# A change to a kernel

A Trainium2 kernel in raw Bass. Each change is traced through the code before it is run; then its result is given, and at the end why.

## The inputs

From the reference program:

~~~python
D_MODEL = 2048
BATCH = 1
SEQ = 256
DEPTH = 2
GRID_W = 64
CTX_LEN = 256
D_MIX = D_MODEL
SGU_WIDTH = D_MIX // 2
SGU_GROUPS = 8
SGU_GROUP_DIM = SGU_WIDTH // SGU_GROUPS
CHUNK = 128
ATTN_WIDTH = D_MIX - SGU_WIDTH
HEAD_DIM = 128
N_Q_HEADS = ATTN_WIDTH // HEAD_DIM
N_KV_HEADS = 2
KV_WIDTH = N_KV_HEADS * HEAD_DIM
Q_BLOCK = 128
ROPE_THETA = 10000.0
EPS = 1e-6
SPLIT_POINTS = (
    SGU_WIDTH,
    2 * SGU_WIDTH,
    3 * SGU_WIDTH,
    3 * SGU_WIDTH + ATTN_WIDTH,
    3 * SGU_WIDTH + ATTN_WIDTH + KV_WIDTH,
    3 * SGU_WIDTH + ATTN_WIDTH + 2 * KV_WIDTH,
)
KV_START = SPLIT_POINTS[3]
KV_END = SPLIT_POINTS[5]
D_IN = SPLIT_POINTS[5] + ATTN_WIDTH
CHUNK_2 = 64
N_EVEN = (DEPTH + 1) // 2
N_ODD = DEPTH // 2
ROPE_THETA_2 = 500000.0
NORM_EPS = 1e-5
A_HEADS = 8
A_HEAD_DIM = 128
A_ROPE_DIM = A_HEAD_DIM // 4
A_NOPE_DIM = A_HEAD_DIM - A_ROPE_DIM
A_V_DIM = 128
A_WIDTH = A_HEADS * A_V_DIM
A_Q_RANK = 512
A_KV_RANK = 256
IDX_HEADS = 16
IDX_DIM = 64
def setup_inputs(seed=0):
    out = dict(first_inputs(seed))
    for name, value in second_inputs(seed + 1).items():
        if name != "x":
            out[name + "_2"] = value
    return out
def setup_inputs(seed=0):
    import zlib
    import numpy as np
    out = dict(_drawn_inputs(seed))
    spreads = {}
    factors = {'ctx': 2.713,
     'norm_w': 3.719,
     'b_mod': 3.207,
     'b_sgu': 5.991,
     'v_norm_w': 7.041,
     'q_norm_w': 8.0,
     'k_norm_w': 8.0,
     'norm_xattn_2': 8.0,
     'norm_mem_2': 8.0,
     'final_norm_2': 23.643,
     'dsa_cq_norm_2': 3.555,
     'dsa_ckv_norm_2': 8.0,
     'dsa_kidx_norm_2': 3.547,
     'rwkv_w2_2': 3.675,
     'rwkv_a0_2': 3.6,
     'rwkv_k_k_2': 117.491,
     'rwkv_k_a_2': 17.704,
     'rwkv_ln_w_2': 25.082,
     'rwkv_ln_b_2': 28.987,
     's5_lam_re_2': 64.0,
     's5_lam_im_2': 22.176,
     's5_log_dt_2': 25.2,
     's5_b_re_2': 30.728,
     's5_b_im_2': 31.28,
     's5_c_re_2': 30.744,
     's5_c_im_2': 31.008,
     's5_b_glu_2': 200.0,
     'norm_ffn_2': 8.0,
     's5_w_glu_2': 38.224,
     'odd_w_in_2': 8.0,
     'odd_w_out_2': 8.0,
     's5_d_2': 8.0}
    for name, (base, spread) in spreads.items():
        noise = np.random.default_rng([zlib.crc32(name.encode()), seed]).standard_normal(out[name].shape)
        drawn = base * np.exp(spread * noise) if base else spread * noise
        out[name] = jnp.asarray(drawn.astype(out[name].dtype))
    for name, factor in factors.items():
        out[name] = (out[name] * factor).astype(out[name].dtype)
    return out
~~~

## The kernel

This version passes the check below. Parts that the changes do not touch are left out, as marked.

~~~python
from contextlib import ExitStack, contextmanager
from collections import defaultdict
import numpy as np
import concourse.bass as bass
from concourse import mybir
from concourse.alu_op_type import AluOpType as ALU
ACT = mybir.ActivationFunctionType
AX = mybir.AxisListType.X
F32 = mybir.dt.float32
F32R = mybir.dt.float32r
I32 = mybir.dt.int32
P = 128
D = 2048
SEQ = 256
TT = SEQ // P
# ... lines 16 to 21 left out
EVEN_COLS = 4240
A_COLS = 880
B_W, B_H, B_D = 1024, 16, 64
RC = 32
NRC = SEQ // RC
# ... lines 27 to 37 left out
class Eng:
    def __init__(self, e, sem, own):
        self.e, self.sem, self.own = e, sem, own
        self.cnt, self.seen = defaultdict(int), defaultdict(int)
# ... lines 42 to 44 left out
    def inc(self, ins, name=None):
        name = name or self.own
        ins.then_inc(self.sem(name), 1)
        self.cnt[name] += 1
        self.last = (name, self.cnt[name])
        return ins
    def sync(self):
        self.e.wait_ge(self.sem(self.last[0]), self.at(*self.last))
    def need(self, name, k=1):
        self.seen[name] += k
        self.e.wait_ge(self.sem(name), self.at(name, self.seen[name]))
    def flag(self, name):
        self.sync()
        self.e.nop().then_inc(self.sem(name), 1)
        self.cnt[name] += 1
    @contextmanager
    def loop(self, n, slopes):
        before = {k: self.cnt[k] + self.seen[k] for k in slopes}
# ... lines 63 to 69 left out
        for k, v in slopes.items():
            assert self.cnt[k] + self.seen[k] - before[k] == v, (k, v, self.cnt[k] + self.seen[k] - before[k])
            if self.cnt[k]:
                self.cnt[k] += v * (n - 1)
            else:
                self.seen[k] += v * (n - 1)
# ... lines 76 to 106 left out
def two_blocks(nc, I, out, stop=None, dbg=None, dump=()):
    ctx = ExitStack()
    with ctx:
        sems = {}
        def sem(name):
            if name not in sems:
                sems[name] = ctx.enter_context(nc.semaphore(name))
            return sems[name]
# ... lines 115 to 150 left out
        stat2 = sb("stat2", [P, 80])
# ... lines 152 to 165 left out
        a_d = dram("a_d", (NRC, B_H, RC, RC))
        t_d = dram("t_d", (NRC, B_H, RC, RC))
        kbv_d = dram("kbv_d", (SEQ, 2, 3, CH))
        o_d = dram("o_d", (SEQ, B_W))
# ... lines 170 to 175 left out
        def view(off, *shape):
            return shaped(big[:, off:off + int(np.prod(shape))], *shape)
# ... lines 178 to 295 left out
        hb = view(8192, TT, EVEN_COLS)
        ya = view(16672, TT, 1024)
        d_q = view(18720, TT, 1024)
        d_qi = view(20768, TT, 1024)
        d_qt = view(22816, 8, SEQ)
        d_qit = view(24864, 8, SEQ)
        d_v = view(26912, TT, 1024)
        d_kt = view(4096, 8, SEQ)
        d_uk = view(6144, 2, 8, HD)
        d_cqt = view(28960, 4, SEQ)
        d_ckt = view(29984, 2, SEQ)
        d_kid = view(0, TT, P)
        d_kit = view(256, 2 * SEQ)
        d_score = view(768, TT, SEQ)
        d_work = view(1280, TT, SEQ)
        d_bias = view(1792, TT, SEQ)
        d_ckw = view(2304, 256)
        d_kiw = view(2560, 64)
        d_krt = view(2624, SEQ)
        d_tmp = view(2880, 1024)
        d_top = view(3904, 8)
        def dsa_units():
            return [dict(q=d_qt[:, h, t * P:(t + 1) * P], k=d_kt[:, h, :],
                         v=[d_v[:, j, h * HD:(h + 1) * HD] for j in range(TT)],
                         out=ya[:, t, h * HD:(h + 1) * HD], gated=False, bias=d_bias[:, t, :])
                    for t in range(TT) for h in range(8)]
        R0, K0, V0, WL0, AL0, GL0 = 880, 1904, 2928, 3952, 4016, 4080
        w_sh = view(18720, TT, 3360)
        w_ar = view(18720, 8, NRC, 2, RC)
        w_bk = view(22816, 8, NRC, 2, RC)
        w_row = view(0, 5, B_W)
        w_mu = [view(6144, 2048), view(25440, 1312)]
        w_t = view(5120, 3, B_W)
        w_t4 = view(26912, B_W)
        w_lt = view(27936, 4, P)
        w_w2 = view(28448, 2, B_W)
        w_g2a = view(0, 2, B_W)
        w_tt = view(0, 64, RC)
        w_kbv = [view(2048 + 1024 * i, 2, 8, B_D) for i in range(2)]
        w_G = [view(26912, 8, 2, RC), view(5120, 8, 2, RC)]
        w_z = view(27936, CH)
        w_A = view(5120, RC, RC)
        w_T = view(6144, RC, RC)
        w_tm = view(0, RC, RC)
        w_a = view(2048, 2, 8 * RC)
# ... lines 341 to 347 stand in the diff
        s_h = [view(20480, S5_STEP, 2, PAIRS), view(8192, S5_STEP, 2, PAIRS)]
        s_u = view(16384, TT, D)
        s_C = view(16384, PAIRS, 2, 32)
        s_lam = view(28672, 12, PAIRS)
        s_l2 = view(29440, 2, 2, PAIRS)
        s_car = view(29696, 3, 2, PAIRS)
        s_ld = view(30080, P)
        s_lr = view(30208, 2, P)
        s_br = view(20480, PAIRS, 16)
        s_bi = view(21504, PAIRS, 16)
        s_be = [view(22528 + 2048 * i, PAIRS, 2, 16) for i in range(2)]
        s_cn = [view(26624 + 1024 * i, KT, 64) for i in range(2)]
        s_ce = [view(12288 + 2048 * i, KT, 2, 64) for i in range(2)]
        s_zs = pair(20480, KT, SEQ)
        s_pre = view(12288, KT, SEQ)
        s_sig = view(16384, TT, D)
        prob_turns = []
        block = ctx.enter_context(nc.Block())
        @block.sync
        def _(sp):
            q = 0
            freed, full = 0, 0
            free_at = []
            def load(g, w_cols, s, slot):
                kt = g.chunk_slots()[s]
                src = g.w[s * KS * P:(s * KS + kt) * P, :].rearrange("(q p) n -> p q n", p=P)
                n0, width = w_cols
                sp.dma_start(ring[:, slot, 1, 0:kt, 0:width], src[:, :, bass.ds(n0, width)]) \
                    .then_inc(sem(f"ring_full{slot}"), 16)
            for st in stages:
                for g in gemms[st]:
                    for c in range(g.n):
                        for s in range(g.slots):
                            for j in range(1 + len(g.riders)):
                                if s < g.slots - 1:
                                    freed += 1
                                    free_at.append(("ring_free", freed))
                                else:
                                    free_at.append(("gemm_full", full + (c + 1) * g.tiles + j))
                    full += g.n * g.tiles + len(g.riders)
                    per = g.body * g.slots
                    def plain(c):
                        nonlocal q
                        for s in range(g.slots):
# ... lines 392 to 420 left out
        def _(pool):
            L = Eng(pool, sem, "pool_step")
            def dma(dst, src, name):
                with nc.allow_non_contiguous_dma(reason="small constant"):
                    pool.dma_start(dst, src).then_inc(sem(name), 16)
            def row(src, n):
                return src.rearrange("(o n) -> o n", o=1).to_broadcast([P, n])
# ... lines 428 to 435 left out
            dma(invf[:, :], row(I["const_invf"], 24), "consts")
            dma(frame[:, :], row(I["start_frame_2"], 1), "consts")
            for l in range(2):
                dma(qk_w[:, l, 0], row(I["q_norm_w"][l], HD), "consts")
                dma(qk_w[:, l, 1], row(I["k_norm_w"][l], HD), "consts")
            dma(x4_in[:, 0:2], I["x"][0].rearrange("(t p) d -> p t d", p=P), "x_in")
            dma(x4_in[:, 2:4], I["ctx"][0].rearrange("(t p) d -> p t d", p=P), "x_in")
            for l in range(2):
# ... lines 444 to 462 left out
                dma(vnw_row, row(I["v_norm_w"][l].rearrange("g d -> (g d)"), B1_HALF), "vnw_in")
# ... lines 464 to 470 left out
                dma(gate_b, row(I["b_mod"][l, 2 * D:3 * D], D), "gate_in")
# ... lines 472 to 475 left out
            if "even" in stages:
# ... lines 477 to 480 left out
                dma(d_ckw, row(I["dsa_ckv_norm_2"][0], 256), "dsa_in")
                dma(d_kiw, row(I["dsa_kidx_norm_2"][0], 64), "dsa_in")
                L.need("uk_zero")
                for rt in range(2):
                    dma(d_uk[:, rt, :, 32:128], I["dsa_w_uk_2"][0][rt * P:(rt + 1) * P], "dsa_in")
                L.need("dqt_ready")
                dma(w_sh[1:P, 0], hb[0:P - 1, 0, A_COLS:], "shift_in0")
                L.need("kt_ready")
                dma(w_mu[0], row(I["rwkv_mu_2"][0, 0:2048], 2048), "mu_in")
                L.need("bias_ready")
                dma(w_mu[1], row(I["rwkv_mu_2"][0, 2048:3360], 1312), "mu_in")
                L.need("dsa_done")
                dma(w_sh[0:1, 1], hb[P - 1:P, 0, A_COLS:], "shift_in")
                dma(w_sh[1:P, 1], hb[0:P - 1, 1, A_COLS:], "shift_in")
                for j, name in enumerate(("w0", "a0", "k_k", "k_a")):
                    dma(w_row[:, j], row(I[f"rwkv_{name}_2"][0], B_W), "rwkv_in")
                dma(w_row[:, 4], row(I["rwkv_r_k_2"][0].rearrange("h d -> (h d)"), B_W), "rwkv_in")
                dma(w_w2[0:64, 0], I["rwkv_w2_2"][0], "rwkv_in")
                dma(w_w2[0:64, 1], I["rwkv_a2_2"][0], "rwkv_in")
                for t in range(TT):
                    L.need("arbk_ready")
                    for j, src in enumerate((hb[:, t, K0:K0 + B_W], w_t4, hb[:, t, V0:V0 + B_W])):
                        by_half = src.rearrange("p (h o d) -> p o h d", o=2, d=B_D)
                        for o in range(2):
                            dma(kbv_d[t * P:(t + 1) * P, o, j].rearrange("s (h d) -> s h d", d=B_D), by_half[:, o], "kbv_out")
                L.need("rows_done")
                dma(w_g2a[:, 0], I["rwkv_g2_2"][0, 0:P], "g2_in")
                dma(w_g2a[0:32, 1], I["rwkv_g2_2"][0, P:160], "g2_in")
                for c in range(NRC):
                    L.need("a_ready")
                    for o in range(2):
                        dma(a_d[c].rearrange("(h o) s t -> o s h t", o=2)[o],
                            w_a[64 * o:64 * o + RC, c % 2].rearrange("p (h t) -> p h t", t=RC), f"a_out{c % 2}")
                for j in range(2):
                    pool.wait_ge(sem(f"a_out{j}"), 16 * NRC)
                dma(w_A.rearrange("p s t -> p (s t)"), a_d.rearrange("c h s t -> (c h) (s t)"), "solve_in")
                L.need("solved")
                dma(t_d.rearrange("c h s t -> (c h) (s t)"), w_T.rearrange("p s t -> p (s t)"), "t_out")
                pool.wait_ge(sem("t_out"), 16)
                pool.wait_ge(sem("kbv_out"), 16 * 6 * TT)
                by_unit = t_d.rearrange("c h s t -> (c h) s t").rearrange("(u o) s t -> o s u t", o=2)
                def chunk_in(c):
                    for o in range(2):
                        for j, (r, x) in enumerate(((0, 0), (RC, 0), (0, 1))):
                            dma(w_kbv[c % 2][64 * o + r:64 * o + r + RC, x].rearrange("p h d -> p (h d)"),
                                kbv_d[c * RC:(c + 1) * RC, o, j], f"kbv_in{c % 2}")
                for o in range(2):
# ... lines 528 to 533 stand in the diff
                        dma(o_d[c * RC:(c + 1) * RC].rearrange("s (h o d) -> o s h d", o=2, d=B_D)[o],
# ... lines 535 to 546 stand in the diff
                if l == 1 and "odd" in stages:
                    L.need("lr_free")
                    for s, d in ((I["s5_lam_re_2"], s_lr[0:64, 0]), (I["s5_lam_im_2"], s_lr[0:64, 1])):
                        dma(d, s[0].rearrange("(r g) p -> r (g p)", g=2), "lam_in")
                    dma(s_ld, row(I["s5_log_dt_2"][0], P), "lam_in")
                    L.need("s5_free")
                    for s, d in ((I["s5_b_re_2"], s_br), (I["s5_b_im_2"], s_bi)):
                        dma(d, s[0].rearrange("(r g) p i -> (g p) r i", g=2), "s5_in")
                    for s, d in ((I["s5_c_re_2"], s_cn[0]), (I["s5_c_im_2"], s_cn[1])):
                        dma(d, s[0].rearrange("g i p -> (g i) p").rearrange("(k c) p -> c k p", c=P), "s5_in")
                    L.need("x_norm_odd")
                    dma(x_d.rearrange("(t p) d -> p t d", p=P), x4, "x_out")
                    pool.wait_ge(sem("x_out"), 32)
                    L.need("s5_done")
                    dma(x4, x_d.rearrange("(t p) d -> p t d", p=P), "x_back")
                if f"xat{l}" in stages:
                    L.need("mem_free")
                    dma(memb, I["mem_2"][0].rearrange("(t p) d -> p t d", p=P), "mem_in")
            if "final" in stages:
                L.need("fin_free")
                dma(view(8192, D), row(I["final_norm_2"], D), "fin_in")
                for t in range(TT):
                    L.need("y_ready")
                    dma(out[0, t * P:(t + 1) * P], xn2[:, t], "y_out")
                pool.wait_ge(sem("y_out"), 16 * TT)
        @block.tensor
        def _(pe):
            E = Eng(pe, sem, "pe_step")
            owners, given = [], defaultdict(int)
            given["act_free"] = 4
            q = 0
            tp_owners, tp_given = [], defaultdict(int)
            def begin(owner):
                g = len(owners)
                if g >= 4:
                    pe.wait_ge(sem(owners[g - 4][0]), owners[g - 4][1])
                given[owner] += 1
                owners.append((owner, given[owner]))
                return acc[g % 4]
            def mod_product(g, bank, kk, slot, k):
                at = 32 * (kk % 4)
                return pe.matmul(bank[at:at + 32, :], silu_c[:, kk, :], ring[:, slot, 1, k, :], start=(kk < 4), stop=(kk >= g.kt - 4))
            def gemm(g, lhs, hook=None):
                nonlocal q
# ... lines 591 to 735 left out
            def block1(l):
# ... lines 737 to 747 left out
                for t in range(tiles):
                    E.need("vn_ready")
                    for half in range(2):
# ... lines 751 to 755 left out
                        E.inc(mm, "unit_full")
# ... lines 757 to 766 left out
                for c in range(4):
                    for cond_ in (1, 0):
                        bank = begin("dve_free")
                        E.inc(pe.matmul(bank[:, :], sel8[:, cond_, :], gate[0:8, 0, c * CH:(c + 1) * CH], start=True, stop=True),
                              "unit_full")
                E.need("feat_ready")
                gemm(g_out, feat_lhs(feat4))
            def even():
# ... lines 775 to 779 left out
                for t in range(TT):
                    turn([hb[:, t, j * P:(j + 1) * P] for j in range(4)])
                    turn([hb[:, t, 512 + j * P:512 + (j + 1) * P] for j in range(2)])
                    turn([d_kid[:, t, :], hb[:, t, 768:800]])
# ... lines 784 to 788 left out
                for h in range(8):
# ... lines 790 to 792 left out
                    E.inc(mm, "unit_full")
# ... lines 794 to 800 left out
                for t in range(TT):
                    for hp in range(8):
                        bank = begin("act_free")
                        E.inc(pe.matmul(bank[:, :], d_qit[:, hp, t * P:(t + 1) * P], d_kit, start=True, stop=True), "unit_full")
# ... lines 805 to 808 left out
                for t in range(TT):
                    E.need("src_ready")
                    for src in (ya[:, t, :], hb[:, t, R0:R0 + B_W]):
# ... lines 812 to 815 left out
            def rwkv():
                pe.wait_ge(sem("rwkv_in"), 16 * 7)
                for t in range(TT):
                    E.need("lora_ready")
                    turn([hb[:, t, WL0:WL0 + 64], hb[:, t, AL0:AL0 + 64]])
                    E.need("lora_t")
                    for j in range(2):
                        for half in range(2):
                            bank = begin("dve_free")
                            E.inc(pe.matmul(bank[:, :], w_lt[0:64, j, :], w_w2[0:64, j, half * CH:(half + 1) * CH],
                                            start=True, stop=True), "unit_full")
                    E.need("sig_ready")
                    for half in range(2):
                        bank = begin("act_free")
                        E.inc(pe.matmul(bank[:, :], tri[:, :], w_t[:, 0, half * CH:(half + 1) * CH], start=True, stop=True),
                              "unit_full")
# ... lines 832 to 835 left out
                    E.inc(mm, "unit_full")
                    E.need("arbk_ready")
                    for a in (w_t[:, 1, :], hb[:, t, R0:R0 + B_W], w_t4, hb[:, t, K0:K0 + B_W]):
# ... lines 839 to 841 left out
                for t in range(TT):
                    turn([hb[:, t, GL0:GL0 + P], hb[:, t, GL0 + P:GL0 + 160]])
                    E.need("lora_t")
                    for half in range(2):
# ... lines 846 to 848 left out
                        E.inc(pe.matmul(bank[:, :], w_lt[0:32, 3, :], w_g2a[0:32, 1, cs], start=False, stop=True), "unit_full")
                def heads(owner, products, rows_out=RC, at=0):
                    banks = [begin(owner) for _ in range(2)]
                    for hp in range(8):
                        for o in range(2):
# ... lines 854 to 858 left out
                            if hp == 7:
                                E.inc(mm, "unit_full")
                ks = [slice(0, 64), slice(64, 128)]
                ts = [slice(0, RC), slice(64, 64 + RC)]
                two = [slice(0, 2 * RC), slice(64, 64 + 2 * RC)]
                for c in range(NRC):
# ... lines 865 to 871 left out
                for c in range(NRC):
# ... lines 873 to 878 left out
                    heads("dve_free", lambda hp, o: state(hp, o, 0) + [(w_G[c % 2][ts[o], hp, 0, :], kbv[ts[o], 1, hp, :])])
                    if c < NRC - 1:
                        within(c + 1)
                    E.need("z_ready")
                    heads("dve_free", lambda hp, o: [(w_tt[ts[o], c * 8 + hp, :], w_z[ts[o], hp * 64:hp * 64 + 64])], at=RC)
                    E.need("u_ready")
                    if c < NRC - 1:
# ... lines 886 to 904 left out
            def ffn(l):
                turn_all(lambda t: xn2[:, t, :], TT, D)
                E.need("feat_ready")
                for half in range(2):
                    g_up, g_down = gemms[f"ffn{l}"][2 * half:2 * half + 2]
                    def turn_hidden(c, i):
                        if c == 0:
                            return
                        for t in range(TT):
                            E.need("sq_ready")
                            bank = tp[len(tp_owners) % 4]
                            E.seen["raw_ready"] += 1
# ... lines 917 to 933 left out
            def odd():
# ... lines 935 to 951 left out
                for b in range(NB + 1):
                    if b < NB:
                        ts = slice(b * S5_STEP, (b + 1) * S5_STEP)
                        for k0 in range(0, KT, per_bank // 2):
                            banks = [begin("act_free") for _ in range(4)]
                            for j in range(4):
                                rows = slice(32 * j, 32 * j + 32)
                                for n in range(per_bank):
                                    k, ri = k0 + n // 2, n % 2
                                    mm = pe.matmul(banks[j][:, n * S5_STEP:(n + 1) * S5_STEP],
                                                   s_B[rows, k, ri, :], s_ut[rows, k, ts], start=True, stop=True)
                                E.inc(mm, "unit_full")
# ... lines 964 to 968 left out
                    if b:
                        E.need("scan_done")
                        for k0 in range(0, KT, per_bank):
# ... lines 972 to 978 left out
                            E.inc(mm, "unit_full")
# ... lines 980 to 999 left out
        def _(act):
# ... lines 1001 to 1009 left out
            def skip(name, k):
                nonlocal g_n
                E.seen[name] += k
# ... lines 1013 to 1072 left out
            def square_sums(src, junk, tiles, eps_col):
# ... lines 1074 to 1076 left out
                E.inc(f(stat2[:, 0:tiles], stat[:, 0:tiles], ACT.Sqrt, bias=eps[:, eps_col:eps_col + 1], scale=1.0 / D), "sd_ready")
            def root(n, n0=0):
                E.need("ms_ready")
                E.inc(f(stat2[:, n0:n], stat[:, n0:n], ACT.Sqrt), "sd_ready")
            def attend(units):
# ... lines 1082 to 1106 left out
                E.seen["pv_full"] += min(n, 2)
# ... lines 1108 to 1128 left out
            def project(item, to_mix=None):
# ... lines 1130 to 1132 left out
                if kind == "mod":
                    def keep(c, cs, t, bank):
                        if n >= 2:
                            if MODS[n - 2][1] < 8:
                                E.seen["cols_full"] = max(E.seen["cols_full"], sum(c < 8 for _, c in MODS[:n - 1]))
                                act.wait_ge(sem("cols_full"), E.seen["cols_full"])
# ... lines 1139 to 1162 left out
            def block1(l):
# ... lines 1164 to 1194 left out
                for item in b1_items[l]:
                    project(item, to_mix)
                    if item[0] == "kv":
                        root(8 * tiles)
                E.flag("proj_done")
                root(72, 32)
                skip("unit_full", 2 * g_out.tiles)
                attend(b1_units(l))
                hi_parts(tiles, D, feat4)
                skip("unit_full", 8)
                stream(g_out)
            def even():
# ... lines 1207 to 1210 left out
                def to_hb(c, cs, t, bank):
                    if c == 7 and t == 1:
                        E.need("x_out", 16)
                    E.inc(f(hb[:, t, cs], bank, ACT.Copy), "act_free")
                evac(g_in, to_hb)
                E.flag("even_h")
                root(6)
# ... lines 1218 to 1221 left out
                for h in range(8):
                    E.inc(f(d_kt[:, h, :], take("unit_full")[:, 0:SEQ], ACT.Copy), "act_free")
# ... lines 1224 to 1228 left out
                for n in range(TT * 8):
                    bank = take("unit_full")
                    if n >= 4:
                        E.need("rl_used")
                    E.inc(f(slots[n % 4], bank, ACT.Relu), "act_free")
                    E.flag("rl_ready")
                E.need("rl_used", 4)
                attend(dsa_units())
                for t in range(TT):
                    if t == 0:
                        E.need("mix_done")
                        for u in range(TT):
                            E.inc(f(hb[:, u, GL0:GL0 + 160], hb[:, u, GL0:GL0 + 160], ACT.Sigmoid))
                    E.inc(f(hb[:, t, WL0:WL0 + 64], hb[:, t, WL0:WL0 + 64], ACT.Tanh), "lora_ready")
                    skip("unit_full", 4)
                    E.need("pre_sig")
                    E.inc(f(w_t[:, 0], w_t[:, 0], ACT.Sigmoid))
                    E.inc(f(w_t4, w_t4, ACT.Sigmoid), "sig_ready")
                    root(B_H)
                    banks = [take("unit_full") for _ in range(3)]
                    E.need("einv_go")
                    for half in range(2):
                        ins = f(w_t[:, 2, half * CH:(half + 1) * CH], banks[half][:, :], ACT.Exp, scale=DECAY)
                        E.inc(ins, "einv_ready")
                    E.need("einc_go")
                    for half in range(2):
                        E.inc(f(w_t[:, 2, half * CH:(half + 1) * CH], banks[half][:, :], ACT.Exp, scale=-DECAY), "act_free")
                    E.inc(f(w_pc[:, :, t * 4:t * 4 + 4], banks[2][:, 0:32].rearrange("p (h c) -> p h c", c=4), ACT.Exp,
                            scale=-DECAY), "act_free")
                    E.inc(f(w_t[:, 0], w_t[:, 0], ACT.Exp, scale=-DECAY), "eexc_ready")
                E.need("kbv_out", 16 * 6 * TT)
                for t in range(TT):
                    for half in range(2):
                        E.inc(f(hb[:, t, K0 + half * CH:K0 + (half + 1) * CH], take("unit_full")[:, :], ACT.Copy), "act_free")
                E.flag("gate_ready")
                skip("unit_full", 2 * NRC)
                skip("unit_full", 4)
                for c in range(NRC):
                    skip("unit_full", 10 if c < NRC - 1 else 4)
                    if c >= 2:
                        E.need(f"o_out{c % 2}", 32)
                    banks = [take("unit_full") for _ in range(2)]
                    for o in range(2):
# ... lines 1272 to 1278 stand in the diff
                g_q, g_kv, g_o = gemms[f"xat{l}"]
                E.need("x_ready")
                square_sums(lambda t: x4[:, t], lambda t: xn2[:, t], TT, 1)
                hi_parts(TT, D, feat)
                evac(g_q, lambda c, cs, t, bank: E.inc(f(xa_q[:, t], bank, ACT.Copy), "act_free"))
                E.need("mem_in", 16)
                square_sums(lambda t: memb[:, t], lambda t: xn2[:, t], TT, 1)
                hi_parts(TT, D, feat)
                evac(g_kv, lambda c, cs, t, bank: E.inc(f(xa_kv[:, t, c * CH:(c + 1) * CH], bank, ACT.Copy), "act_free"))
                E.flag("xqk_ready")
                attend(xat_units())
                hi_parts(TT, 512, xa_ot)
                stream(g_o)
            def ffn(l):
                E.need("x_ready")
                square_sums(lambda t: x4[:, t], lambda t: xn2[:, t], TT, 1)
                hi_parts(TT, D, feat)
                def relu2(c, cs, t, bank):
                    dst = HID[c % 2][:, t]
                    E.inc(f(dst, bank, ACT.Relu), "act_free")
                    E.sync()
                    E.inc(f(dst, dst, ACT.Square), "sq_ready")
                for half in range(2):
                    g_up, g_down = gemms[f"ffn{l}"][2 * half:2 * half + 2]
                    evac(g_up, relu2, counts=("sq_ready", "raw_ready", "hi_ready"))
                    hi_parts(TT, CH, lambda t, k, n: hidden(g_up.n - 1, 0, 0, t))
                    stream(g_down)
            def odd():
                g_in, g_glu, g_out = gemms["odd"]
                E.need("x_ready")
                square_sums(lambda t: x4[:, t], lambda t: xn2[:, t], TT, 1)
                hi_parts(TT, D, feat)
                E.need("s5_ang")
                E.inc(f(s_lam[:, 2], s_lam[:, 2], ACT.Exp), "s5_dt")
                E.need("s5_ang")
                E.inc(f(s_lam[:, 3], s_lam[:, 3], ACT.Exp))
                E.inc(f(s_lam[:, 5], s_lam[:, 5], ACT.Sin))
                E.inc(f(s_lam[:, 6], s_lam[:, 6], ACT.Sin), "s5_trig")
                evac(g_in, copy_to(s_u))
                E.flag("s_u_ready")
                NB = SEQ // S5_STEP
                per_bank = CH // S5_STEP
                for b in range(NB + 1):
                    if b < NB:
                        if b == 1:
                            E.need("c_ready")
                        for k0 in range(0, KT, per_bank // 2):
                            for j in range(4):
                                bank = take("unit_full")
# ... lines 1328 to 1330 left out
                    if b:
                        ts = slice((b - 1) * S5_STEP, b * S5_STEP)
                        for h, k0 in enumerate(range(0, KT, per_bank)):
                            skip("unit_full", 1)
                            E.need("y_ready_s5")
                            E.inc(f(s_ut[:, k0:k0 + per_bank, ts], stage[:, h].rearrange("p (k t) -> p k t", t=S5_STEP),
# ... lines 1337 to 1367 left out
        def _(dve):
# ... lines 1369 to 1375 left out
            def skip(name, k):
                nonlocal g_n
                E.seen[name] += k
# ... lines 1379 to 1384 left out
            def tt(out, a, b, op, name=None):
                return E.inc(dve.tensor_tensor(out, a, b, op), name)
            def ts(out, a, s1, s2, op0, op1=None, name=None):
                ins = dve.tensor_scalar(out, a, s1, s2, op0, op1) if op1 is not None else dve.tensor_scalar(out, a, s1, s2, op0)
                return E.inc(ins, name)
# ... lines 1390 to 1397 left out
            def norm(src, dst, tiles, name="src_ready"):
                E.need("sd_ready")
                E.inc(dve.reciprocal(stat2[:, 0:tiles], stat2[:, 0:tiles]))
                E.sync()
                for t in range(tiles):
                    ts(dst(t), src(t), stat2[:, t:t + 1], None, ALU.mult, name=name)
# ... lines 1404 to 1484 left out
            def attend(units):
                nonlocal g_n, t_n
                n = len(units)
                for i in range(n + 2):
                    if i < n:
                        u, s = units[i], i % 2
                        nk = u["k"].shape[-1]
                        if u["bias"] is None:
# ... lines 1493 to 1497 left out
                            ts(att_s[:, s:s + 1], att_s[:, 4 + s:5 + s], -HD ** -0.5, None, ALU.mult, name="nmax_ready")
                        else:
# ... lines 1500 to 1504 left out
                            ts(att_s[:, s:s + 1], att_s[:, 4 + s:5 + s], -1.0, None, ALU.mult, name="nmax_ready")
                    if 0 <= i - 1 < n:
                        E.need("tp_full")
                        t_n += 1
                        E.inc(dve.reciprocal(att_s[:, 8 + (i - 1) % 4:9 + (i - 1) % 4], att_s[:, 2 + (i - 1) % 2:3 + (i - 1) % 2]))
                    if i >= 2:
# ... lines 1511 to 1515 left out
                        else:
                            ts(u["out"], bank[:, 0:HD], att_s[:, r:r + 1], None, ALU.mult, name="dve_free")
                E.sync()
            def wrap(ang, r, rc):
# ... lines 1520 to 1522 left out
                ts(rc, ang, 1.0 / TWO_PI, magic, ALU.mult, ALU.add)
                E.sync()
                ts(rc, rc, -magic, None, ALU.add)
# ... lines 1526 to 1531 left out
                ts(rc, r, TWO_PI / 4, TWO_PI / 2, ALU.add, ALU.is_gt)
                E.sync()
                ts(rc, rc, -TWO_PI, TWO_PI / 4, ALU.mult, ALU.add)
# ... lines 1535 to 1537 left out
                for v in (r, rc):
                    ts(v, v, top, -top, ALU.min, ALU.max)
            if "load" in stages:
# ... lines 1541 to 1551 left out
                for t in range(TT):
                    ts(angle[:, 2, 24 * t:24 * t + 24], invf[:, :], stat[:, t:t + 1], None, ALU.mult)
# ... lines 1554 to 1557 left out
            def project(item, hook=None):
# ... lines 1559 to 1567 left out
                if kind == "mod":
                    if n < 8:
                        stream(mods[n])
                    else:
                        E.seen["gemm_full"] += 1
# ... lines 1573 to 1592 left out
            def block1(l):
# ... lines 1594 to 1598 left out
                def gate_u(c, i):
# ... lines 1600 to 1603 left out
                    if c == 5:
# ... lines 1605 to 1608 left out
                        ts(stat[:, 0:8 * tiles], stat[:, 0:8 * tiles], 1.0 / HD, 1e-6, ALU.mult, ALU.add, "ms_ready")
                        E.flag("stage_free")
                def norm_v():
                    E.need("sd_ready")
                    E.inc(dve.reciprocal(stat2[:, 0:8 * tiles], stat2[:, 0:8 * tiles]))
                    E.sync()
                    for t in range(tiles):
                        v = blocks(vb[:, t], HD)
                        tt(v, v, along(stat2[:, t * 8:t * 8 + 8], HD), ALU.mult)
# ... lines 1618 to 1642 left out
                for t in range(tiles):
                    for half in range(2):
                        bank = take("unit_full")
# ... lines 1646 to 1653 left out
                ts(stat[:, 32:72], stat[:, 32:72], 1.0 / HD, 1e-6, ALU.mult, ALU.add, "ms_ready")
                E.need("sd_ready")
                E.inc(dve.reciprocal(stat2[:, 32:72], stat2[:, 32:72]))
                E.sync()
                for t in range(4):
                    k = blocks(kvb[:, t, 0:256], HD)
                    parts = [(k, 2, stat2[:, 64 + t * 2:66 + t * 2], 1)]
                    if t < tiles:
                        parts.append((blocks(qb[:, t], HD), 8, stat2[:, 32 + t * 8:40 + t * 8], 0))
# ... lines 1663 to 1697 left out
                for c in range(4):
                    for cond_ in (1, 0):
                        cs = slice(c * CH, (c + 1) * CH)
                        tt(gate[:, cond_, cs], take("unit_full")[:, :], gate_b[:, cs], ALU.add, "dve_free")
# ... lines 1702 to 1721 left out
            def even():
# ... lines 1723 to 1732 left out
                for t in range(TT):
                    for j, (c0, cw) in enumerate(((0, 512), (512, 256), (800, 64))):
                        v = hb[:, t, c0:c0 + cw]
# ... lines 1736 to 1740 left out
                        ts(s, s, 1.0 / cw, 1e-5, ALU.mult, ALU.add)
                E.flag("ms_ready")
                E.need("sd_ready")
                E.inc(dve.reciprocal(stat2[:, 0:6], stat2[:, 0:6]))
# ... lines 1745 to 1747 left out
                for t in range(TT):
                    for j, (c0, cw) in enumerate(((0, 512), (512, 256), (800, 64))):
                        v = hb[:, t, c0:c0 + cw]
                        dst = v if j < 2 else d_kid[:, t, 0:64]
                        ts(dst, v, stat2[:, 3 * t + j:3 * t + j + 1], None, ALU.mult)
# ... lines 1753 to 1755 left out
                    ts(hb[:, t, 864:880], hb[:, t, 864:880], 0.25 * 0.125, None, ALU.mult)
                    E.sync()
                    rotate(hb[:, t, 768:784].unsqueeze(1), hb[:, t, 784:800].unsqueeze(1),
# ... lines 1759 to 1775 left out
                skip("unit_full", 8)
# ... lines 1777 to 1789 left out
                for t in range(TT):
                    score = d_score[:, t]
                    for hp in range(8):
                        E.need("rl_ready")
                        r = slots[(t * 8 + hp) % 4]
                        for o in range(2):
                            h = 2 * hp + o
                            w = hb[:, t, 864 + h:865 + h]
                            name = "rl_used" if o else "dve_step"
                            if h == 0:
                                ts(score, r[:, 0:SEQ], w, None, ALU.mult)
# ... lines 1801 to 1815 left out
                    ts(d_bias[:, t], work, TAKEN, None, ALU.is_equal)
                    E.sync()
                    ts(d_bias[:, t], d_bias[:, t], -1.0, 1e30, ALU.add, ALU.mult)
                skip("unit_full", 16)
# ... lines 1820 to 1826 left out
            def rwkv():
# ... lines 1828 to 1831 left out
                for t in range(TT):
                    if t:
                        E.need("shift_in", 32)
                    parts = [(hb[:, t, A_COLS + c0:A_COLS + c0 + cw], w_sh[:, t, c0:c0 + cw], mu)
# ... lines 1836 to 1847 left out
                for t in range(TT):
                    T0, T1, T2, T4 = w_t[:, 0], w_t[:, 1], w_t[:, 2], w_t4
                    r, k, v = (hb[:, t, o:o + B_W] for o in (R0, K0, V0))
# ... lines 1851 to 1856 left out
                    for dst, b in ((T0, w0), (T4, a0)):
                        for half in range(2):
                            cs = slice(half * CH, (half + 1) * CH)
                            tt(dst[:, cs], take("unit_full")[:, :], b[:, cs], ALU.add, "dve_free")
# ... lines 1861 to 1863 left out
                    means(stat[:, 0:B_H], T1, B_H, B_D, T2)
                    E.sync()
                    ts(stat[:, 0:B_H], stat[:, 0:B_H], 1e-24, None, ALU.max, name="ms_ready")
                    E.need("sd_ready")
                    E.inc(dve.reciprocal(stat2[:, 0:B_H], stat2[:, 0:B_H]))
                    E.sync()
                    tt(blocks(T1, B_D), blocks(T1, B_D), along(stat2[:, 0:B_H], B_D), ALU.mult)
# ... lines 1871 to 1878 left out
                    E.inc(dve.tensor_reduce(w_bon[:, t], blocks(T2, B_D), AX, ALU.add))
                    tt(T4, T4, T1, ALU.mult)
                    E.flag("einv_go")
                    banks = [take("unit_full") for _ in range(3)]
# ... lines 1883 to 1898 left out
                for t in range(TT):
# ... lines 1900 to 1903 left out
                    skip("unit_full", 2)
                E.need("gate_ready")
                strict, upto = (lambda o, n: over(mask32[64 * o:64 * o + RC, 0:RC], n)), (lambda o, n: over(mask32[64 * o:64 * o + RC, RC:], n))
                for c in range(NRC):
                    if c >= 2:
                        E.need(f"a_out{c % 2}", 32)
                    for o in range(2):
                        rs = slice(64 * o, 64 * o + RC)
                        bank = take("unit_full")
# ... lines 1913 to 1916 left out
                E.inc(dve.memset(flat_t, 0.0))
                E.sync()
                E.inc(dve.memset(flat_t[:, 0:RC * RC:RC + 1], 1.0))
                E.sync()
                for i in range(1, RC):
                    tt(w_tm[:, 0:i, 0:i], w_T[:, 0:i, 0:i], over(w_A[:, 0:i, i], i), ALU.mult)
                    E.sync()
                    E.inc(dve.tensor_reduce(w_T[:, 0:i, i], w_tm[:, 0:i, 0:i], AX, ALU.add, negate=True))
                    E.sync()
                E.flag("solved")
                rs = [slice(64 * o, 64 * o + RC) for o in range(2)]
                us = [slice(64 * o + RC, 64 * o + 2 * RC) for o in range(2)]
                def within(c):
                    G = w_G[c % 2]
                    for o in range(2):
                        bank = take("unit_full")[rs[o], :].rearrange("p (h a t) -> p h a t", a=2, t=RC)
                        for a, m in ((0, strict), (1, upto)):
                            tt(G[rs[o], :, a, :], bank[:, :, a, :], m(o, 8), ALU.mult, "dve_free" if a else None)
                    for o in range(2):
                        bank = take("unit_full")[us[o], 0:8 * RC]
                        tt(G[us[o], :, 1, :], blocks(bank, RC), over(mask32[us[o], RC:], 8), ALU.mult, "dve_free")
                    E.flag("G_ready")
                within(0)
                for c in range(NRC):
                    for o in range(2):
                        E.inc(dve.tensor_copy(w_z[rs[o]], take("unit_full")[rs[o], :]), "dve_free")
                    E.flag("z_ready")
                    if c < NRC - 1:
                        within(c + 1)
                    for o in range(2):
                        ts(w_kbv[c % 2][us[o], 1].rearrange("p h d -> p (h d)"), take("unit_full")[us[o], :], -1.0, None,
                           ALU.mult, name="dve_free")
                    E.flag("u_ready")
                    if c < NRC - 1:
                        new = w_st[(c + 1) % 2]
                        for o in range(2):
                            ks = slice(64 * o, 64 * o + 64)
                            old, dst = (w[ks].rearrange("p h d -> p (h d)") for w in (w_st[c % 2], new))
                            bank = take("unit_full")[ks, :]
                            if c == 0:
                                E.inc(dve.tensor_copy(dst, bank), "dve_free")
                            else:
                                tt(dst, old, bank, ALU.add, "dve_free")
                        E.sync()
# ... lines 1961 to 1968 stand in the diff
                    E.sync()
                    ts(m, m, 1.0 / B_D, None, ALU.mult)
                    E.sync()
                    tt(blocks(o, B_D), blocks(o, B_D), along(m, B_D), ALU.subtract)
# ... lines 1973 to 1992 stand in the diff
                    tt(o, o, g, ALU.mult, "src_ready")
                    E.sync()
                E.flag("rwkv_done")
            def xat(l):
                g_q, g_kv, g_o = gemms[f"xat{l}"]
                E.flag("mem_free")
                norm(lambda t: x4[:, t], lambda t: xn2[:, t], TT)
                turn_split(feat, TT, D, lambda t: col(f"norm_xattn{l}"))
                stream(g_q)
                norm(lambda t: memb[:, t], lambda t: memb[:, t], TT)
                turn_split(feat, TT, D, lambda t: col(f"norm_mem{l}"))
                stream(g_kv)
                for t in range(TT):
                    for dst in (xa_qt, xa_kt):
                        E.inc(dve.tensor_copy(dst[:, :, t * P:(t + 1) * P],
                                              turned()[:, :].rearrange("p (k t) -> p k t", t=P)), "tp_free")
                E.flag("qkt_ready")
                attend(xat_units())
                for t in range(TT):
                    E.inc(dve.nop(), "src_ready")
                turn_split(xa_ot, TT, 512)
                residual(g_o)
            def ffn(l):
                if l == 0:
                    E.flag("lr_free")
                norm(lambda t: x4[:, t], lambda t: xn2[:, t], TT)
                turn_split(feat, TT, D, lambda t: col(f"norm_ffn{l}"))
                for half in range(2):
                    g_up, g_down = gemms[f"ffn{l}"][2 * half:2 * half + 2]
                    def hidden(c, i):
                        at = 4 * (c - 1)
                        if c == 0:
                            return
                        if not isinstance(i, int):
                            at = i * (4 * g_up.body) + at
                        parts = [hid_t.at_reg(at, 4, slice(t * P, (t + 1) * P)) for t in range(TT)]
                        for d in parts:
                            bank = turned()[:, :].rearrange("p (k t) -> p k t", t=P)
                            E.inc(dve.tensor_copy(d.raw, bank), "raw_ready")
                        for d in parts:
                            take_rest(d)
                    stream(g_up, hidden, ("tp_full", "raw_ready", "hi_ready", "dve_step"))
                    hidden(g_up.n, 0)
                    E.flag("feat_ready")
                    residual(g_down, done=half == 1)
            def odd():
# ... lines 2039 to 2052 left out
                ts(lam(0), lam(0), -1e-4, None, ALU.min)
# ... lines 2054 to 2067 left out
                ts(lam(9), lam(7), -1.0, None, ALU.add)
                E.sync()
                E.inc(dve.reciprocal(lam(10), lam(10)))
# ... lines 2071 to 2083 left out
                ts(s_l2[:, 1, 1], lam(8), -1.0, None, ALU.mult)
# ... lines 2085 to 2096 left out
                for ri in range(2):
                    for g in range(2):
                        ts(s_ce[ri][:, :, g, :], s_cn[ri], gmask[:, g:g + 1], -1.0 if ri else 1.0, ALU.mult, ALU.mult)
# ... lines 2100 to 2132 left out
                for b in range(NB + 1):
                    if b < NB:
                        skip("unit_full", 2 * KT * S5_STEP * 4 // CH)
# ... lines 2136 to 2140 left out
                    if b:
                        ts_ = slice((b - 1) * S5_STEP, b * S5_STEP)
                        for h, k0 in enumerate(range(0, KT, per_bank)):
# ... lines 2144 to 2149 left out
                            bank = take("unit_full")[:, :].rearrange("p (k t) -> p k t", t=S5_STEP)
# ... lines 2151 to 2240 left out
~~~

## The check

Each version is built for the chip and then run in the instruction-level simulator with its race detector on. The run must end, and the outputs must be finite and agree with the reference within bounds. A version can fail by a data race, a semaphore race, a deadlock, NaN or inf, wrong values, a read of memory that it has not written, or a refusal by the build. The simulator fills memory that was never written with NaN and refuses most reads of bytes that still belong to an earlier tile. The race detector takes semaphore waits and drains, with what follows from them, as order. Queue order serves between TensorE's matmuls and transposes, except in the row-tile case below; on another engine it does not order a compute instruction's write after an earlier compute instruction's read, whatever the distance. It also counts as data races, when nothing orders them, two engines on one PSUM bank and 32-partition quadrant, reads included; two matmuls from different row tiles of one tiling mode into one bank and quadrant; and two Pool instructions in which different Q7 cores both read or both write the same 16 partitions, the cores being counted from each operand's start partition. A wait on an engine's compute instruction covers its earlier compute instructions. Most reads of SBUF or PSUM bytes last written under another tensor's name are refused, padding included.

## Change 1, to the kernel above

~~~diff
--- before.py
+++ after.py
@@ -341,7 +341,7 @@
         w_st = [view(7168 + 512 * i, 8, B_D) for i in range(2)]
         w_pc = sb("w_pc", [P, 8, NRC])
         w_bon = sb("w_bon", [P, TT, B_H])
-        w_ln = view(0, 2, B_W)
+        w_ln = [view(4096, B_W), view(6144, B_W)]
         w_o = stage
         s_B = view(0, KT, 2, P)
         s_ut = view(4096, KT, SEQ)
@@ -528,6 +528,8 @@
                     dma(w_tt[64 * o:64 * o + RC], by_unit[o], "t_in")
                 chunk_in(0)
                 chunk_in(1)
+                dma(w_ln[0], row(I["rwkv_ln_w_2"][0], B_W), "ln_in")
+                dma(w_ln[1], row(I["rwkv_ln_b_2"][0], B_W), "ln_in")
                 for c in range(NRC):
                     L.need("o_ready")
                     for o in range(2):
@@ -535,12 +537,11 @@
                             w_o[64 * o:64 * o + RC, c % 2].rearrange("p (h d) -> p h d", d=B_D), f"o_out{c % 2}")
                     if c + 2 < NRC:
                         chunk_in(c + 2)
-                for j in range(2):
-                    pool.wait_ge(sem(f"o_out{j}"), 16 * NRC)
-                for t in range(TT):
-                    dma(hb[:, t, R0:R0 + B_W], o_d[t * P:(t + 1) * P], "o_in")
-                dma(w_ln[:, 0], row(I["rwkv_ln_w_2"][0], B_W), "o_in")
-                dma(w_ln[:, 1], row(I["rwkv_ln_b_2"][0], B_W), "o_in")
+                    if c == NRC // 2 or c == NRC - 1:
+                        t = c // (NRC - 1)
+                        for j in range(2):
+                            pool.wait_ge(sem(f"o_out{j}"), 32 * len(range(j, c + 1, 2)))
+                        dma(hb[:, t, R0:R0 + B_W], o_d[t * P:(t + 1) * P], f"o_in{t}")
                 L.need("rwkv_done")
                 dma(x4, x_d.rearrange("(t p) d -> p t d", p=P), "x_back")
             for l in range(2):
@@ -1272,7 +1273,8 @@
                         ts = slice(64 * o, 64 * o + RC)
                         E.inc(f(w_o[ts, c % 2], banks[o][ts, :], ACT.Copy), "act_free")
                     E.flag("o_ready")
-                root(2 * B_H)
+                for t in range(TT):
+                    root((t + 1) * B_H, t * B_H)
                 hi_parts(TT, D, feat_e)
                 stream(g_out)
             def xat(l):
@@ -1961,8 +1963,10 @@
                         tt(new, new, along(w_pc[:, :, c], B_D), ALU.mult)
                         E.flag("st_ready")
                     skip("unit_full", 2)
-                E.need("o_in", 64)
-                for t in range(TT):
+                dve.wait_ge(sem("unit_full"), E.seen["unit_full"])
+                E.need("ln_in", 32)
+                for t in range(TT):
+                    E.need(f"o_in{t}", 16)
                     o = hb[:, t, R0:R0 + B_W]
                     m = stat[:, t * B_H:(t + 1) * B_H]
                     E.inc(dve.tensor_reduce(m, blocks(o, B_D), AX, ALU.add))
@@ -1973,20 +1977,18 @@
                     E.sync()
                     means(m, o, B_H, B_D, w_t[:, 0])
                     E.sync()
-                    ts(m, m, 1.0 / B_D, 64e-5, ALU.mult, ALU.add)
-                    E.sync()
-                E.flag("ms_ready")
-                E.need("sd_ready")
-                E.inc(dve.reciprocal(stat2[:, 0:2 * B_H], stat2[:, 0:2 * B_H]))
-                E.sync()
-                for t in range(TT):
-                    o, g, v = (hb[:, t, x:x + B_W] for x in (R0, K0, V0))
+                    ts(m, m, 1.0 / B_D, 64e-5, ALU.mult, ALU.add, name="ms_ready")
+                    g, v = (hb[:, t, x:x + B_W] for x in (K0, V0))
                     tt(blocks(w_t[:, 0], B_D), blocks(v, B_D), along(w_bon[:, t], B_D), ALU.mult)
+                    E.need("sd_ready")
+                    sd = stat2[:, t * B_H:(t + 1) * B_H]
+                    E.inc(dve.reciprocal(sd, sd))
+                    E.sync()
                     tt(blocks(o, B_D), blocks(o, B_D), along(stat2[:, t * B_H:(t + 1) * B_H], B_D), ALU.mult)
                     E.sync()
-                    tt(o, o, w_ln[:, 0], ALU.mult)
-                    E.sync()
-                    tt(o, o, w_ln[:, 1], ALU.add)
+                    tt(o, o, w_ln[0], ALU.mult)
+                    E.sync()
+                    tt(o, o, w_ln[1], ALU.add)
                     E.sync()
                     tt(o, o, w_t[:, 0], ALU.add)
                     E.sync()
~~~

### Trace

1. The hunks in order.
 - `w_ln` moves from `view(0, 2, B_W)` to `[view(4096, B_W), view(6144, B_W)]`.
 - Pool issues the two `w_ln` DMAs before the chunk loop, on `ln_in`.
 - The two `o_in` DMAs move into the loop, at c=4 and c=7, on `o_in0` and `o_in1`, behind `o_out0` and `o_out1` waits.
 - ACT: `root(2 * B_H)` becomes `root(16, 0)`, then `root(32, 16)`.
 - DVE: `E.need("o_in", 64)` becomes a raw wait on `unit_full`, plus `ln_in` 32 and `o_in{t}` 16.
 - DVE: the statistics loop and the scaling loop merge, with one `ms_ready` and one `sd_ready` per t.

2. Space at `w_ln`. `w_ln[0]` is big columns 4096..5119 and `w_ln[1]` is 6144..7167. The chunk-phase neighbours are:
 - `w_tt` 0..2047
 - `w_kbv` 2048..3071 and 3072..4095
 - `w_G[1]` 5120..5631
 - `w_st` 7168..8191
 - `w_G[0]` 26912 up and `w_z` 27936 up

 None of these meets either row. The scratch `w_t[:, 0]` is 5120..6143, exactly between the two. No bytes are shared while the rows are live.

3. Who held those bytes before the early DMA? Columns 4096..5119 were `w_row[:, 4]`, used by DVE in the row stage. Pool passes `L.need("rows_done")` and later `L.need("solved")`, and `flag` begins with `self.sync()`, so the DVE reads are finished. Columns 6144..7167 were `w_t[:, 1]`, then `w_T`. PE's transposes of `w_t[:, 1]` precede the products that DVE took before `a_ready`. `w_T` was written by DVE before `solved`, then read by the `t_out` DMA.

4. Could the `ln_in` DMA overwrite `w_T` while `t_out` still reads it? The Trainium skill's DMA page says that DMAs of one queue are not ordered by the queue, only by the completion semaphore. Pool executes `pool.wait_ge(sem("t_out"), 16)` before `chunk_in(0)` and the new DMAs. That is the single `t_out` DMA's full increment, so the suspicion closes there.

5. Pool loop counts, with NRC=8. Each chunk puts two DMAs of 16 on `o_out{c%2}`.
 - First trip, c=0: no new line runs. `chunk_in(2)` is issued as before.
 - Middle trip, c=4: t = 4//7 = 0. `range(0,5,2)` has 3 members, so `o_out0` >= 96. `range(1,5,2)` has 2, so `o_out1` >= 64. Chunks 0,2,4 give exactly 96 and chunks 1,3 exactly 64. Chunk 5 has not been issued, so no other increment can fill the wait.
 - Last trip, c=7: t=1. Both waits are 128, the same as the removed `16 * NRC`.

6. Does `o_in0` read only landed data? It reads `o_d` rows 0..127, chunks 0..3, all covered by step 5. Chunks 5..7 write rows 160..255, which are disjoint. `o_in1` reads rows 128..255 after all chunks. The bytes are both landed and stable.

7. The destination of `o_in0` is now overwritten while the recurrence still runs. It is `hb[:, 0, 880:1904]`. The chunk products printed here take `w_G`, `kbv`, `w_tt` and `w_z`. The row stage turned `hb[:, t, R0...]` earlier, and `w_ar` is the turned form. PE finished that turn before DVE set `a_ready`, which Pool waited on. ACT's gate copies write columns 1904..2927 and DVE's v is at 2928 up. The body of PE's chunk loop is partly left out, but nothing printed reads `hb` R0 there.

8. The removed `o_in` 64 also told DVE that the last products were finished. DVE now writes `w_t[:, 0]` at 5120..6143 in `means`, over `w_G[1]`, which PE reads at c=7. Is that ordered, when `o_in0` proves only c=4? On the last trip DVE takes two z banks and two u banks, then `skip("unit_full", 2)`. ACT's figures agree: skip 4, then two takes. So `E.seen["unit_full"]` includes both output heads of c=7, and `dve.wait_ge(sem("unit_full"), E.seen["unit_full"])` waits for them. Each `E.inc(mm, "unit_full")` is on a matmul, and a wait covers earlier PE work. PE prints no further `unit_full` in the chunk phase, only turns next. The body of `at` is left out; this wait is outside loops, where raw `seen` is used elsewhere too. The `w_G[1]` overwrite is ordered.

9. The `ms_ready` and `sd_ready` exchange. For t=0 the `ts` on `stat[:, 0:16]` carries `ms_ready`; ACT's `root(16, 0)` needs one and writes `stat2[:, 0:16]` with `sd_ready`; DVE needs one. For t=1 the same happens on 16:32. There are two increments and two needs in each direction. ACT's `root` for t=0 reads 0:16, and DVE later writes only `stat` 16:32. `stat2` has 80 columns. The increment is on the producing instruction, behind an `E.sync()` after `means`.

10. Same-engine hazards. The VectorE page warns that the DRAIN does not make a read-after-write safe. The bonus product writes `w_t[:, 0]` after `means` used it; the `E.sync()` between them covers that. `reciprocal(sd, sd)` follows `E.need("sd_ready")`, and the `E.sync()` after it covers both the bonus product and the reciprocal before `tt(... along(stat2 ...))`. Both `w_ln` products and the `w_t` add are separated by syncs. At t=1 the first write to `w_t[:, 0]` follows the closing sync of t=0. Nothing is left between instructions.

11. `ln_in` and `o_in{t}`. `ln_in` has two DMAs and a wait of 32, the full total. Each `o_in{t}` has one DMA and a wait of 16. No partial count can meet a wait.

12. Possible cycle: DVE waits for the last `unit_full`; ACT's next wait is `ms_ready`, after it has taken the last banks. PE's last heads need `u_ready`, which DVE flags before its `unit_full` wait, and banks freed before that. Pool at c=4 waits only for issued DMAs, after `chunk_in(6)`. No engine waits in a circle.

13. After `src_ready` of t=0, could ACT write `feat_e` while DVE at t=1 reads `w_ln`? The definition of `feat_e` is left out. ACT reaches `hi_parts` only after the second `ms_ready`. `x_back` still waits for `rwkv_done`. No printed line shows a clash, and what remains is an unseen address.

14. Weighing. No fault was found. The riskiest new access is DVE's early write of `w_t[:, 0]` over `w_G[1]`, closed by the added `unit_full` wait. Next comes the `w_ln[1]` DMA over `w_T`, closed by the `t_out` wait. Values are unchanged, since the arithmetic is the same per tile. The forecast is a pass, with small doubt from the unprinted `feat_e` and `at`.

Verdict before the run: it passes the check (chance of passing: 87 in 100).

### Result

The version passed the check.

## Why change 1 passed

A near version failed with a semaphore race:

~~~text
SemaphoreRace: Pool (I-3204) waits for semaphore $156 o_out0 >= 80, which can be met by Pool (I-3195) (incremented it to 80) and also by Pool (I-3196) (incremented it to 96): on hardware the wait may pass after either.
~~~

From that version to this one:

~~~diff
--- before.py
+++ after.py
@@ -541,5 +541,5 @@
                         t = c // (NRC - 1)
                         for j in range(2):
-                            pool.wait_ge(sem(f"o_out{j}"), 16 * (c + (c + j + 1) % 2) if t == 0 else 16 * NRC)
+                            pool.wait_ge(sem(f"o_out{j}"), 32 * len(range(j, c + 1, 2)))
                         dma(hb[:, t, R0:R0 + B_W], o_d[t * P:(t + 1) * P], f"o_in{t}")
                 L.need("rwkv_done")
~~~

The place most easily broken is Pool's read of `o_d` in the middle of the chunk loop. Each chunk puts two DMAs of 16 on `o_out{c%2}`. At c=4, chunks 0, 2 and 4 have issued six on `o_out0` (96), and chunks 1 and 3 have issued four on `o_out1` (64). `32 * len(range(j, c + 1, 2))` gives exactly 96 and 64, so every issued DMA must have finished. At c=7 both waits are 128.

The near version's expression gives 16 * (4 + 1) = 80 for j=0 and 64 for j=1. The message reports that 80 can be met after the increment to 80 and also after the one to 96. These are likely chunk 4's two DMAs. The wait therefore names no definite set of finished DMAs. The semaphore race rule comes from the check and the message. The Trainium skill's DMA page gives the ground: DMAs in flight that share a semaphore can fill one another's count, since nothing orders their completions.

Removing `E.need("o_in", 64)` also made `o_in0` too early a sign for DVE's write of `w_t[:, 0]` over `w_G[1]`. The line `dve.wait_ge(sem("unit_full"), E.seen["unit_full"])` holds DVE back until c=7's output heads are done. No run shows the version without it.

On a chip. No chip run of this version is shown, and a pass in the simulator leaves that open.

The trace in hindsight. Step 5 decided it: it recounted 96 and 64 at c=4 and 128 at c=7, and saw that chunk 5 is not yet issued. Step 8 closed the other real risk with the `unit_full` wait.

Step 10 is false in "Both `w_ln` products": `w_ln[0]` enters with `ALU.mult`, `w_ln[1]` with `ALU.add`. The syncs it counts are there.

Steps 3 and 7 rest on left-out lines for what precedes `a_ready`, and step 7 also on PE's partly printed chunk loop. Step 8 rests on the unprinted body of `at` and on the order of PE's last heads, and step 13 on the address of `feat_e`. The pass settles these doubts for the simulator only.

To carry over. When a wait on a semaphore shared by several DMAs moves into the issuing loop, count the DMAs issued by that trip and check that the threshold equals their full total on each semaphore, unless the increments beyond it are ordered after those it counts.
